# A change to a kernel

A Trainium2 kernel in raw Bass. Each change is traced through the code before it is run; then its result is given, and at the end why.

## The inputs

From the reference program:

~~~python
D_MODEL = 1024
BATCH = 1
SEQ = 256
DEPTH = 2
MEM_LEN = 256
HEAD_DIM = 64
EPS = 1e-6
A_WIDTH = D_MODEL // 2
A_HEADS = A_WIDTH // HEAD_DIM
MOBA_BLOCK = 256
MOBA_TOPK = 3
MOBA_QCHUNK = 64
B_HEADS = 4
B_VW = D_MODEL // 4
B_DV = B_VW // B_HEADS
B_DK = B_DV // 2
B_KW = B_HEADS * B_DK
GATE_RANK = 16
GATE_TEMP = 16.0
GLA_CHUNK = 64
M_WIDTH = D_MODEL // 4
M_HEADS = 4
M_DH = M_WIDTH // M_HEADS
IN_SPLITS = (A_WIDTH, A_WIDTH, A_WIDTH, A_WIDTH,
             B_KW, B_KW, B_VW, B_VW, GATE_RANK,
             M_WIDTH, M_WIDTH)
IN_PROJ = sum(IN_SPLITS)
CHUNK = 64
N_MIXERS = 2
D_FF = 256 * ((8 * D_MODEL // 3 + 255) // 256)
RMS_EPS = 1e-6
L2_EPS = 1e-6
SC_WIDTH = 3
GDN_HEAD_DIM = 128
GDN_K_HEADS = D_MODEL // 128
GDN_V_HEADS = 2 * GDN_K_HEADS
GDN_KEY_DIM = GDN_K_HEADS * GDN_HEAD_DIM
GDN_VAL_DIM = GDN_V_HEADS * GDN_HEAD_DIM
GDN_CONV_WIDTH = 4
GDN_CONV_DIM = 2 * GDN_KEY_DIM + GDN_VAL_DIM
GDN_IN_DIM = GDN_CONV_DIM + GDN_VAL_DIM + 2 * GDN_V_HEADS
def setup_inputs(seed=0):
    out = dict(first_inputs(seed))
    for name, value in second_inputs(seed + 1).items():
        if name != "x":
            out[name + "_2"] = value
    return out
def setup_inputs(seed=0):
    import zlib
    import numpy as np
    out = dict(_drawn_inputs(seed))
    spreads = {}
    factors = {'g_q_moba': 8.0,
     'g_k_moba': 8.0,
     'b_gate_up': 2.892,
     'g_gla_out': 5.729,
     'g_mem': 8.0,
     'g_q_mem': 8.0,
     'g_k_mem': 8.0,
     'gdn_dt_bias_2': 64.0,
     'gdn_norm_w_2': 35.909,
     'gdn_a_log_2': 8.0}
    for name, (base, spread) in spreads.items():
        noise = np.random.default_rng([zlib.crc32(name.encode()), seed]).standard_normal(out[name].shape)
        drawn = base * np.exp(spread * noise) if base else spread * noise
        out[name] = __import__('jax').numpy.asarray(drawn.astype(out[name].dtype))
    for name, factor in factors.items():
        out[name] = (out[name] * factor).astype(out[name].dtype)
    return out
~~~

## The kernel

This version passes the check below. Parts that the changes do not touch are left out, as marked.

~~~python
import math
import numpy as np
import concourse.bass as bass
from concourse import mybir
from contextlib import ExitStack
F32 = mybir.dt.float32
F32R = mybir.dt.float32r
BF16 = mybir.dt.bfloat16
U8 = mybir.dt.uint8
ACT = mybir.ActivationFunctionType
ALU = mybir.AluOpType
AX = mybir.AxisListType
# ... lines 13 to 21 left out
class Chain:
    def __init__(self, eng, sem):
        self.eng, self.sem, self.n = eng, sem, 0
# ... lines 25 to 32 left out
class Signal:
    def __init__(self, sem, base):
        self.sem, self.base = sem, base
    def __call__(self, n):
        return self.sem, self.base + n
class Net:
    def __init__(self, nc, ctx, dram):
# ... lines 40 to 52 left out
        self.x_hi = self.sb("x_hi", [P, KT, T], F32R)
        self.x_lo = self.sb("x_lo", [P, KT, T], F32R)
# ... lines 55 to 74 left out
        self.unit_used = self.sem("unit_used")
        self.act_chain = self.sem("act_chain")
        self.dve_chain = self.sem("dve_chain")
# ... lines 78 to 90 left out
    def columns(self, ap, width=P, side=0):
# ... lines 92 to 103 left out
    def sb(self, name, shape, dt=F32):
        t = self.ctx.enter_context(self.nc.sbuf_tensor(self.prefix + name, shape, dt))
        size = {BF16: 2, U8: 1}.get(dt, 4) * math.prod(shape[1:])
        if size % 64:
            self.ctx.enter_context(self.nc.sbuf_tensor(self.prefix + name + "_end", [P, 64 - size % 64], U8))
        return t
    def scratch_dram(self, name, shape):
        return self.nc.dram_tensor(name, shape, F32, kind="Internal").ap()
    def ps(self, name):
        return self.ctx.enter_context(self.nc.psum_tensor(name, [P, 512], F32))
    def shared_sem(self, name, total=0):
        if name not in self.shared:
            self.shared[name] = [self.sem(name), 0]
        sem, base = self.shared[name]
        self.shared[name][1] += total
        return Signal(sem, base)
    def sem(self, name):
        return self.ctx.enter_context(self.nc.semaphore(name))
class Walk:
    def __init__(self, net, eng, chain_sem=None):
        self.net, self.eng, self.u = net, eng, 0
        self.chain = Chain(eng, chain_sem) if chain_sem is not None else None
    def load(self, dst_dims, src):
        u, net = self.u, self.net
        if u >= RING:
            self.eng.wait_ge(net.unit_used, u - RING + 1)
# ... lines 130 to 141 left out
    def split_hi(self, half=None, half_done=None):
        net, v, act = self.net, self.u, self.eng
# ... lines 144 to 149 left out
        if v >= RING:
            act.wait_ge(net.unit_used, v - RING + 1)
# ... lines 152 to 157 left out
        net, v, dve = self.net, self.u, self.eng
# ... lines 159 to 172 left out
        net, pe = self.net, self.eng
        n = nk * pieces * width
        assert net.sizes[u] == n, (u, net.sizes[u], n)
        hi = net.w_hi[:, u % RING, 0:n].rearrange("p (k c n) -> p k c n", k=nk, c=pieces)
        lo = net.w_lo[:, u % RING, 0:n].rearrange("p (k c n) -> p k c n", k=nk, c=pieces)
# ... lines 178 to 184 left out
    def unit(self, x_hi, x_lo, k0, nk, width, banks, start, stop, pieces=1, quarter=None, ahead=0):
        net, u, pe = self.net, self.u + ahead, self.eng
# ... lines 187 to 193 left out
        if quarter in (None, 3):
            mm.then_inc(net.unit_used, 1)
            self.u += 1
        return mm
    def turned_unit(self, x_hi, x_lo, nk, width, bank, quarter):
        net, u, pe = self.net, self.u, self.eng
        n = nk * width
        assert net.sizes[u] == n, (u, net.sizes[u], n)
        hi = net.w_hi[:, u % RING, 0:n].rearrange("p (k n) -> p k n", k=nk)
        lo = net.w_lo[:, u % RING, 0:n].rearrange("p (k n) -> p k n", k=nk)
# ... lines 204 to 210 left out
        if quarter == 3:
            mm.then_inc(net.unit_used, 1)
            self.u += 1
    def first_units(self, pre, banks):
        net, pe = self.net, self.eng
        for tt in range(TT):
            for h in range(2):
                pe.wait_ge(*pre.lo(pre.groups.index((tt, h)) + 1))
                for q in range(2):
                    if pre.joined and (tt, h, q) == (0, 1, 1):
                        pre.turn(pe, 2)
                        pre.turn(pe, 3)
                    self.unit(net.x_hi, net.x_lo, 4 * h, 4, 512, banks, h == 0, h == 1, quarter=2 * tt + q,
                              ahead=h if tt == 0 else 0)
    def last_units(self, post, parts):
        net, pe = self.net, self.eng
        u = self.u
        for tt in range(TT):
            for n, (x_hi, x_lo, k0, ready) in enumerate(parts):
                if tt == 0:
                    pe.wait_ge(net.w_lo_ready, u + n + 1)
                    if ready is not None:
                        pe.wait_ge(*ready)
                for c in range(2):
                    mm = self.piece(u + n, x_hi, x_lo, k0, 2, 512, 2, tt, c, range(2), net.A[2 * tt + c][:, :],
                                    False, n == len(parts) - 1)
                    if n == len(parts) - 1 and (tt, c) != (1, 1):
                        mm.then_inc(post.bank_done.sem, 1)
                    if n == len(parts) - 1 and (tt, c) == (1, 0) and post.then is not None:
                        post.then.turn(pe, 0)
                        post.then.turn(pe, 1)
                if tt == 1:
# ... lines 243 to 249 stand in the diff
        if self.joined:
            self.groups = [(0, 0), (0, 1), (1, 0), (1, 1)]
        else:
            self.groups = [(0, 0), (1, 0), (0, 1), (1, 1)]
        self.turned = net.shared_sem("pre_turned", 4)
        self.gained = net.shared_sem("pre_gained", 4)
        self.hi = net.shared_sem("pre_x_hi", 4)
        self.lo = net.shared_sem("pre_x_lo", 4)
        self.r_ready = net.shared_sem("pre_r", 1)
        self.x = net.x if x is None else x
        self.x_hi = net.x_hi if x_hi is None else x_hi
        self.x_lo = net.x_lo if x_lo is None else x_lo
        self.banks = [net.G[0], net.G[1], net.M[0], net.M[1]]
    def part(self, m, n):
        tt, h = self.groups[n]
        return m[:, 4 * h:4 * h + 4, tt * P:(tt + 1) * P]
    def turn(self, pe, n):
        tt, h = self.groups[n]
        if self.joined:
            pe.wait_ge(*self.x_ready(n + 1))
        elif self.x_step:
            pe.wait_ge(*self.x_ready(self.x_step * (n // 2 + 1)))
        for k in range(4):
            mm = pe.transpose(self.banks[n][:, k * P:(k + 1) * P],
                              self.x[:, tt, (4 * h + k) * P:(4 * h + k + 1) * P], self.net.ident[:, :])
        mm.then_inc(self.turned.sem, 1)
    def pe(self, pe):
        for n in range(4):
            self.turn(pe, n)
    def round(self, w, n):
        w.eng.wait_ge(*self.gained(n + 1))
        w.eng.activation(self.part(self.x_hi, n), self.y(n), ACT.Copy).then_inc(self.hi.sem, 1)
    def act(self, w):
        for n in range(4):
            self.round(w, n)
    def y(self, n):
        return self.net.tmp[:, n % 2, :].rearrange("p (k t) -> p k t", k=4)
    def gain(self, dve, n):
        tt, h = self.groups[n]
        dve.wait_ge(*self.turned(n + 1))
        if n >= 2:
            dve.wait_ge(*self.lo(n - 1))
        dve.tensor_tensor(self.y(n), self.banks[n][:, :].rearrange("p (k t) -> p k t", k=4),
                          self.g[:, 4 * h:4 * h + 4].unsqueeze(2).to_broadcast([P, 4, P]), ALU.mult)           .then_inc(self.gained.sem, 1)
    def rest(self, dve, n):
        dve.wait_ge(*self.hi(n + 1))
        dve.tensor_tensor(self.part(self.x_lo, n), self.y(n), self.part(self.x_hi, n).bitcast(F32),
                          ALU.subtract).then_inc(self.lo.sem, 1)
    def dve(self, w):
        dve = w.eng
        for n in range(4):
            self.gain(dve, n)
            if n:
                self.rest(dve, n - 1)
        self.rest(dve, 3)
        dve.wait_ge(*self.lo(4))
    def act_r(self, w, r=None):
        act, net = w.eng, self.net
# ... lines 308 to 311 left out
        if r is not None:
            act.activation(r[:, :], net.ss[:, :], ACT.Exp, scale=-0.5).then_inc(self.r_ready.sem, 1)
            act.wait_ge(*self.r_ready(1))
            return
        act.activation(net.r[:, :], net.ss[:, :], ACT.Exp, scale=-0.5).then_inc(self.r_ready.sem, 1)
class Post:
    def __init__(self, net, name, g_row, scale, brow_free):
        self.net, self.g_row, self.scale, self.brow_free = net, g_row, scale, brow_free
        self.then = None
        self.loaded = net.shared_sem("post_brow", 16)
        self.squared = net.shared_sem("post_squared", 4)
        self.half_split = net.shared_sem("post_half_split", 1)
        self.bank_done = net.shared_sem("post_bank", 3)
        self.r_ready = net.shared_sem("post_r", 2)
        self.scaled = net.shared_sem("post_scaled", 4)
        self.x_ready = net.shared_sem("post_x", 4)
# ... lines 328 to 331 left out
    def squares(self, w, tt, c):
        act, net = w.eng, self.net
        if (tt, c) == (1, 1):
            act.wait_ge(net.unit_used, self.end)
# ... lines 336 to 339 left out
    def root(self, w, tt):
        act, net = w.eng, self.net
# ... lines 342 to 345 left out
        act.activation(net.post_r[:, tt:tt + 1], ss, ACT.Exp, scale=-0.5).then_inc(self.r_ready.sem, 1)
    def act(self, w):
        then = self.then
        w.split_hi()
        self.squares(w, 0, 0)
        w.split_hi(0, self.half_split.sem)
        self.squares(w, 0, 1)
        self.root(w, 0)
        w.split_hi(1)
        if then is not None:
            then.round(w, 0)
        self.squares(w, 1, 0)
        if then is not None:
            then.round(w, 1)
        self.squares(w, 1, 1)
        self.root(w, 1)
        if then is not None:
            then.round(w, 2)
            then.round(w, 3)
    def weigh(self, dve, tt, c):
        net, bank = self.net, self.net.A[2 * tt + c][:, :]
# ... lines 367 to 369 left out
    def add(self, dve, tt):
        net = self.net
        dve.wait_ge(*self.r_ready(tt + 1))
        dve.wait_ge(*self.scaled(2 * tt + 2))
        for c in range(2):
            cols = net.x[:, tt, c * 512:(c + 1) * 512]
            dve.scalar_tensor_tensor(out=cols, in0=net.A[2 * tt + c][:, :], scalar=net.post_r[:, tt:tt + 1],
                                     in1=cols, op0=ALU.mult, op1=ALU.add).then_inc(self.x_ready.sem, 1)
    def dve(self, w):
        dve, then = w.eng, self.then
        w.split_lo()
        w.split_lo(0, self.half_split(1))
        dve.wait_ge(*self.loaded(16))
        self.weigh(dve, 0, 0)
        self.weigh(dve, 0, 1)
        self.add(dve, 0)
        if then is not None:
            then.gain(dve, 0)
            then.gain(dve, 1)
            then.rest(dve, 0)
            then.rest(dve, 1)
        w.split_lo(1)
        self.weigh(dve, 1, 0)
        self.weigh(dve, 1, 1)
        self.add(dve, 1)
        if then is not None:
            then.gain(dve, 2)
            then.gain(dve, 3)
            then.rest(dve, 2)
            then.rest(dve, 3)
            dve.wait_ge(*then.lo(4))
        dve.wait_ge(*self.x_ready(4))
class Ffn:
    def __init__(self, net, name, w_gu, w_dn, pre_g, post_row, before, brow_free):
        self.net, self.w_gu, self.w_dn = net, w_gu, w_dn
        self.steps = w_dn.shape[0] // 256
        self.pre = Pre(net, name, pre_g, before)
        self.post = Post(net, name, post_row, 0.5, brow_free)
        self.x_ready = self.post.x_ready
        self.clamped = net.shared_sem("ffn_gate", self.steps)
        self.gated = net.shared_sem("ffn_sigmoid", self.steps)
        self.hidden = net.shared_sem("ffn_hidden", self.steps)
        self.h_turned = net.shared_sem("ffn_h_turned", self.steps)
        self.h_hi = net.shared_sem("ffn_h_hi", self.steps)
        self.h_lo = net.shared_sem("ffn_h_lo", self.steps)
        last = self.steps - 1
        order = [("g", 0, 0), ("g", 0, 1), ("g", 1, 0), ("g", 1, 1), ("d", 0)]
        for j in range(2, last):
            order += [("g", j, 0), ("g", j, 1), ("d", j - 1)]
        order[-1:] = [("g", last, 0), ("g", last, 1), ("d", last - 2), ("d", last - 1), ("d", last)]
        self.order, u0 = order, len(net.sizes)
        self.unit_end = {unit: u0 + n + 1 for n, unit in enumerate(order)}
        net.sizes += [4 * 512] * len(order)
        self.post.end = u0 + len(order)
# ... lines 424 to 433 left out
        for unit in self.order:
# ... lines 435 to 448 left out
        net = self.net
# ... lines 450 to 453 left out
    def turn(self, w, j):
        net, pe = self.net, w.eng
        pe.wait_ge(*self.hidden(j + 1))
        bank = self.turn_bank(j)
        for kk in range(2):
            for tt in range(TT):
                mm = pe.transpose(bank[:, kk * T + tt * P:kk * T + (tt + 1) * P],
                                  self.h[:, tt, kk * P:(kk + 1) * P], net.ident[:, :])
        mm.then_inc(self.h_turned.sem, 1)
    def down(self, w, j):
        net = self.net
        w.eng.wait_ge(*self.h_lo(j + 1))
        w.unit(self.hT_hi, self.hT_lo, 2 * (j % 2), 2, 512, [net.A[0:2], net.A[2:4]], j == 0, False, pieces=2)
    def pe(self, w):
        net, pe = self.net, w.eng
        if not self.pre.joined:
            self.pre.pe(pe)
        w.first_units(self.pre, [[net.A[0]], [net.A[1]]])
        if self.pre.joined:
            pe.wait_ge(*self.pre.gained(4))
        self.gate_up(w, 1, 0)
        self.turn(w, 0)
        self.gate_up(w, 1, 1)
        self.down(w, 0)
        self.turn(w, 1)
        last = self.steps - 1
        for j in range(2, last):
            self.gate_up(w, j, 0)
            self.gate_up(w, j, 1)
            if j < last - 1:
                self.down(w, j - 1)
                self.turn(w, j)
        self.gate_up(w, last, 0)
        self.turn(w, last - 1)
        self.gate_up(w, last, 1)
        self.down(w, last - 2)
        self.turn(w, last)
        w.last_units(self.post, [(self.hT_hi, self.hT_lo, 2 * (j % 2), self.h_lo(j + 1)) for j in (last - 1, last)])
# ... lines 492 to 502 left out
    def act(self, w):
        act = w.eng
        if not self.pre.joined:
            self.pre.act(w)
        w.split_hi()
        self.pre.act_r(w)
        w.split_hi()
        act.wait_ge(*self.pre.r_ready(1))
        self.sigmoid(w, 0)
        for j in range(1, self.steps):
            w.split_hi()
            self.hid_hi(w, j - 1)
            if j < self.steps - 1:
                w.split_hi()
            self.sigmoid(w, j)
            w.split_hi()
        self.hid_hi(w, self.steps - 1)
        self.post.act(w)
    def clamp(self, w, j):
        net, dve = self.net, w.eng
        dve.wait_ge(net.unit_used, self.unit_end["g", j, 1])
# ... lines 524 to 528 left out
        net, dve = self.net, w.eng
# ... lines 530 to 542 left out
    def dve(self, w):
        dve = w.eng
        if not self.pre.joined:
            self.pre.dve(w)
        w.split_lo()
        dve.wait_ge(*self.pre.r_ready(1))
        self.clamp(w, 0)
        w.split_lo()
        self.gate(w, 0)
        for j in range(1, self.steps):
            w.split_lo()
            self.hid_lo(w, j - 1)
            if j < self.steps - 1:
                w.split_lo()
            self.clamp(w, j)
            self.gate(w, j)
            w.split_lo()
        self.hid_lo(w, self.steps - 1)
        self.post.dve(w)
HD = 64
HEADS_A, HEADS_M, HEADS_B = 8, 4, 4
DK_B = 32
RANK = 16
LEVELS = [64, 32, 16, 8, 4, 2, 1]
# ... lines 567 to 573 stand in the diff
    unit:mem:0:2
    unit:mem:0:3
    unit:mem:1:0 rms:x hi:3:0 xpre
    unit:mem:1:1
    unit:mem:1:2
    unit:mem:1:3
    unit:rb:0:0 hi:3:1 lo:3:0
    unit:rb:0:1 evac:mem
    unit:rb:0:2 hi:4:0 hi:4:1
    unit:rb:0:3 evac:rb lo:3:1 norm1:mk turn:rb lo:4:0
# ... lines 584 to 586 left out
    unit:b:0:3 z norm2:mk
    unit:b:1:0 lo:5:1
    unit:b:1:1 decay
    unit:b:1:2
    unit:b:1:3 hi:6:0 hi:6:1 lo:6:0 evac:b hi:7:0 hi:7:1 lo:6:1
    unit:gb:0:0
    unit:gb:0:1
    unit:gb:0:2 kexp turn:qkb
    unit:gb:0:3 evac:gb hi:8:0 hi:8:1 hi:9:0 lo:7:0 lo:7:1
    unit:m:0:0 turn:mk
# ... lines 597 to 624 left out
    unit:va:1:1 turn:qa1 gate2:b
    unit:va:1:2
    unit:va:1:3 turn:ka0 gate2:m hi:16:0 pv:9 evac:va pturn:10 hi:16:1 scores:0
    unit:ga:0:0
    unit:ga:0:1 lo:15:0 turn:ka1
    unit:ga:0:2 pturn:11 gfin
    unit:ga:0:3 lo:15:1 pv:10 pturn:0 hi:17:0 hi:17:1 scores:2 pv:11 pturn:1 join:1 jgate:1
    unit:ga:1:0
    unit:ga:1:1
    unit:ga:1:2 lo:16:0 cturn:2 cturn:3 lo:16:1
    unit:ga:1:3 evac:ga pv:0 pturn:2 pv:1 pturn:3 gate1:a gate_ln gate_exp lo:17:0 scores:4 gate2:a pv:2 pv:3
    out:0:1:0
    out:0:1:1
    out:0:1:2 pturn:4 join:2 hi:18:0 hi:18:1 lo:17:1 pturn:5 scores:6
    out:0:1:3 jgate:2
    out:1:1:0 lo:18:0 lo:18:1
    out:1:1:1 pv:4 pturn:6 cturn:0 pv:5 pturn:7 pv:6 pv:7 join:3 jgate:3 hi:19:0 hi:19:1
    out:0:0:0
    out:0:0:2 cturn:1 hi:20:0
    out:1:1:2
    out:1:1:3 hi:20:1 hi:21:0 hi:21:1 lo:19:0 lo:19:1 lo:20:0 lo:20:1
    out:0:0:1
    out:0:0:3 add:0
# ... lines 648 to 654 stand in the diff
        self.net, self.l, self.x_before, self.name = net, l, (before[0] if l else None), name
        self.w_in, self.w_mem, self.w_out = dram["w_in"][l], dram["w_mem_kv"][l], dram["w_out"][l]
        self.mem_dram = dram["mem"][0].rearrange("(t p) d -> p t d", p=P)
        self.w_gate_up = dram["w_gate_up"][l]
        self.g_gla_row = dram["g_gla_out"][l:l + 1, :]
        self.prev = self.next = None
        self.mem_g = net.vectors("g_mem", l, side=2)
        self.x_g = net.vectors("g_pre", l, side=2)
        self.before = before
# ... lines 664 to 670 stand in the diff
        self.items = [int(x[1]) + one for x in self.steps if x[0] == "scores" for one in range(2)]
        self.misc = [x for x in self.steps if x[0] in ("turn", "z", "pturn", "cturn")]
        self.cturns = [x for x in self.steps if x[0] == "cturn"]
        self.g_uses = [use for x in self.steps for use in self.pair(x)]
        s = lambda n, total: net.shared_sem(f"block_{n}", total)
        self.mem_loaded, self.small_loaded = s("mem_loaded", 16 if l else 0), s("small_loaded", 32)
# ... lines 677 to 684 left out
        self.maxed = s("maxed", len(self.items))
        self.probs = s("probs", len(self.items))
# ... lines 687 to 695 left out
        self.cat_lo = s("cat_lo", 4)
        self.x_ready = s("x", 2)
# ... lines 698 to 703 left out
        self.u_out = len(net.sizes) - 4
    def tensors(self, net):
# ... lines 706 to 710 left out
        self.cat = net.sb("cat", [P, TT, D])
# ... lines 712 to 719 left out
        self.decay = net.sb("decay", [P, T])
# ... lines 721 to 725 left out
        self.r_mem = net.sb("r_mem", [P, TT])
        self.mx, self.nm = net.sb("mx", [P, 12, 2]), net.sb("nm", [P, 12, 2])
        self.rs, self.rr = net.sb("rs", [P, 2, 12]), net.sb("rr", [P, 2, 12])
        with ExitStack() as alias:
            keep, net.ctx = net.ctx, alias
            self.mem_hi = net.sb("mem_hi", [P, KT, T], F32R)
            self.mem_lo = net.sb("mem_lo", [P, KT, T], F32R)
            net.ctx = keep
        self.QE = net.sb("QE", [P, 8, T])
        self.KE = net.sb("KE", [P, 8, T])
        self.src = {"mk": (self.y["mem"][:, :, 0:256], 4), "qm": (self.y["m"][:, :, 0:256], 4),
                    "qa": (self.y["qa"][:, :, :], 8), "ka": (self.y["ka"][:, :, :], 8),
                    "gla": (self.cat[:, :, 512:768], 4)}
        self.gate_src = {"b": (self.y["gb"][:, :, :], self.gate[:, :, 512:768]),
# ... lines 740 to 746 stand in the diff
    def pair(self, step):
        if step[0] == "levels":
            return [("level", 2 * int(step[1]) + one, step[2]) for one in range(2)]
        if step[0] == "scores":
            return [("score", int(step[1]) + one) for one in range(2)]
# ... lines 752 to 756 left out
    def item_no(self, n):
        return self.items.index(n)
    def pool(self, pool):
        net = self.net
        if self.x_before is not None:
            pool.wait_ge(*self.prev.misc_done(len(self.misc)))
            pool.dma_start(self.cat[:, :, :], self.mem_dram).then_inc(self.mem_loaded.sem, 16)
        if self.x_before is not None:
            pool.wait_ge(*self.prev.cat_part(4))
        pool.dma_start(self.w_gate[:, :], self.w_gate_up).then_inc(self.small_loaded.sem, 16)
        pool.dma_start(self.g_gla[:, :], self.g_gla_row.partition_broadcast(P)).then_inc(self.small_loaded.sem, 16)
    def sp(self, w):
        def cols(m, rows, at, width):
            return m[rows[0]:rows[1], at:at + width].rearrange("(k p) n -> p k n", p=P)
        for step in self.steps:
# ... lines 772 to 776 left out
            elif step[1] == "mem":
                if self.prev is None:
                    half = (slice(None), slice(None), slice(h * 512, (h + 1) * 512))
                    w.eng.dma_start(self.cat[half], self.mem_dram[half]).then_inc(w.net.mem_halves[h], 16)
# ... lines 781 to 790 left out
    def pe(self, w):
        net, pe = self.net, w.eng
        ident = net.ident
        def take_misc(step):
            n = self.misc_no(step)
            if n >= 2 and self.misc[n - 2][0] == "cturn":
                pe.wait_ge(*self.cat_lo(self.cturns.index(self.misc[n - 2]) + 1))
# ... lines 798 to 800 left out
        def take_g(use):
            n = self.g_no(use)
            if n >= 2:
                before = self.g_uses[n - 2]
                if before[0] == "level":
                    pe.wait_ge(*self.levels_in(self.level_no(before)))
                elif before[1] >= HEADS_A:
                    pe.wait_ge(*self.probs(self.item_no(before[1]) + 1))
                else:
                    pe.wait_ge(*self.maxed(self.item_no(before[1]) + 1))
            return net.G[n % 2]
        for step in self.steps:
            kind = step[0]
            if kind == "mempre" and self.prev is None:
                pe.wait_ge(net.mem_halves[0], 16)
                self.mempre.turn(pe, 0)
                self.mempre.turn(pe, 1)
# ... lines 818 to 828 stand in the diff
                    pe.wait_ge(net.params, 16 * net.late_loads)
                    for side in range(2):
                        mm = pe.transpose(net.A[2][:, side * P:(side + 1) * P], net.rows[:, side, :], ident[:, :])
                    mm.then_inc(net.rows_turned, 1)
                self.xpre.pe(pe)
            elif kind == "unit":
                c, h, q = step[1], int(step[2]), int(step[3])
                i = 2 * self.evacs.index(c)
                if h == 0 and q % 2 == 0:
                    if i == 2 and q == 0 and self.prev is None:
                        pe.wait_ge(net.cols_ready, 2)
                    if i + q // 2 > 2 and (c != "rb" or q == 0):
                        pe.wait_ge(*self.evacuated(i + q // 2 - 2))
                    elif i + q == 0 and self.x_before is not None:
                        pe.wait_ge(*self.x_before(1))
                banks = [[net.A[i % 3]], [net.A[(i + 1) % 3]]]
                if c == "mem":
                    pe.wait_ge(*self.mempre.lo(self.mempre.groups.index((q // 2, h)) + 1))
                    w.unit(self.mem_hi, self.mem_lo, 4 * h, 4, 512, banks, h == 0, h == 1, quarter=q)
                elif c == "rb":
                    if q == 0:
                        pe.wait_ge(*self.xpre.lo(4))
                    w.turned_unit(net.x_hi, net.x_lo, KT, RANK, banks[0][0], q)
# ... lines 852 to 855 left out
            elif kind == "turn":
# ... lines 857 to 861 left out
                elif y == "rb":
                    pe.wait_ge(*self.xpre.r_ready(1))
# ... lines 864 to 875 left out
            elif kind == "z":
                bank = take_misc(step)
                pe.wait_ge(*self.misc_free(self.misc_no(("turn", "rb")) + 1))
# ... lines 879 to 927 left out
            elif kind == "scores":
                heads = [(use[1], take_g(use)) for use in self.pair(step)]
                if heads[0][0] < HEADS_A:
                    pair, qT, kT = heads[0][0] // 2, self.qaT, self.kaT
                    pe.wait_ge(*self.misc_free(self.misc_no(("turn", f"qa{pair // 2}")) + 1))
                    pe.wait_ge(*self.misc_free(self.misc_no(("turn", f"ka{pair // 2}")) + 1))
                    spans = [(0, P), (P, T)]
                else:
                    pe.wait_ge(*self.misc_free(self.misc_no(("turn", "qm")) + 1))
# ... lines 937 to 945 left out
            elif kind == "pturn":
# ... lines 947 to 949 left out
                pe.wait_ge(*self.probs(i + 1))
# ... lines 951 to 954 left out
            elif kind == "pv":
                n = int(step[1])
                i = self.item_no(n)
                pe.wait_ge(*self.misc_free(self.misc_no(("pturn", step[1])) + 1))
# ... lines 959 to 964 left out
                if n < HEADS_A:
                    pe.wait_ge(*self.evacuated(2 * self.evacs.index("va") + 2))
# ... lines 967 to 977 left out
            elif kind == "cturn":
# ... lines 979 to 981 left out
                for kk in range(2):
                    for tt in range(TT):
                        k = 2 * grp + kk
                        mm = pe.transpose(bank[:, kk * T + tt * P:kk * T + (tt + 1) * P],
                                          self.cat[:, tt, k * P:(k + 1) * P], ident[:, :])
                mm.then_inc(self.misc_done.sem, 1)
            elif kind == "out":
                c, h, q = (int(x) for x in step[1:4])
                if h == 1:
                    pe.wait_ge(*self.cat_lo(2))
# ... lines 992 to 995 left out
                else:
                    pe.wait_ge(*self.cat_lo(3 if q % 2 == 0 and c == 0 else 4))
# ... lines 998 to 1001 left out
    def act(self, w):
        net, act = self.net, w.eng
        for step in self.steps:
            kind = step[0]
            if kind == "mempre" and self.prev is None:
# ... lines 1007 to 1014 stand in the diff
                    act.activation(net.cols[:, 0:2, :], net.A[2][:, 0:2 * P], ACT.Copy).then_inc(net.cols_ready, 1)
                    act.wait_ge(net.cols_ready, 2)
                self.xpre.act(w)
# ... lines 1018 to 1023 stand in the diff
                assert w.u == self.u0 + int(step[1])
                w.split_hi(int(step[2]))
            elif kind == "evac":
                c = step[1]
                i = 2 * self.evacs.index(c)
                act.wait_ge(net.unit_used, self.unit_end(c))
                if c == "b":
                    act.wait_ge(*self.xpre.r_ready(1))
                if c == "rb":
# ... lines 1033 to 1036 left out
                r = self.r_mem if c == "mem" else net.r
# ... lines 1038 to 1040 left out
            elif kind == "norm1":
# ... lines 1042 to 1101 left out
            elif kind == "scores":
                for use in self.pair(step):
# ... lines 1104 to 1117 left out
                    ins.then_inc(self.probs.sem, 1)
    def unit_end(self, c):
        n = self.u0
        for step in self.steps:
            if step[0] == "unit" and step[3] == "3":
                n += 1
                if step[1] == c and (step[2] == "1" or c in ("gb", "rb")):
                    return n
    def dve(self, w):
        net, dve = self.net, w.eng
        for step in self.steps:
            kind = step[0]
            if kind == "mempre" and self.prev is None:
                self.mempre.gain(dve, 0)
                self.mempre.gain(dve, 1)
                w.split_lo()
                self.mempre.rest(dve, 0)
                self.mempre.rest(dve, 1)
                self.mempre.gain(dve, 2)
                self.mempre.gain(dve, 3)
                self.mempre.rest(dve, 2)
# ... lines 1139 to 1146 stand in the diff
                self.xpre.dve(w)
            elif kind == "rms" and step[1] == "x":
                w.chain.mark(dve.memset(self.ones[:, :], 1.0))
                w.chain(dve.memset(self.att[:, :, :, :], 0.0))
            elif kind == "lo":
                assert w.u == self.u0 + int(step[1])
                w.split_lo(int(step[2]))
            elif kind == "norm1":
# ... lines 1155 to 1158 left out
                if y != "gla":
                    c = {"mk": "mem", "qm": "m"}.get(y, y)
# ... lines 1161 to 1167 left out
                dve.tensor_reduce(self.ssh[:, i, 0:n].rearrange("p (t h) -> p t h", t=TT),
                                  sq.rearrange("p t (h d) -> p t h d", d=HD), AX.X, ALU.add)\
# ... lines 1170 to 1182 left out
            elif step == ("turn", "rb"):
                m = self.misc_no(step)
                dve.wait_ge(*self.evacuated(2 * self.evacs.index("rb") + 2))
# ... lines 1186 to 1203 left out
            elif kind == "spread":
                dve.wait_ge(*self.b_exp(1))
                dve.wait_ge(*self.misc_free(self.misc_no(("turn", "qkb")) + 1))
# ... lines 1207 to 1250 left out
            elif kind == "gfin":
                dve.wait_ge(*self.normed(self.norms.index("gla") + 1))
# ... lines 1253 to 1280 left out
            elif kind == "join":
# ... lines 1282 to 1286 left out
                dve.wait_ge(*self.probs(i0 + 4))
# ... lines 1288 to 1304 left out
            elif kind == "cturn":
# ... lines 1306 to 1308 left out
                dve.tensor_tensor(self.catT_lo[g][:, 2 * g:2 * g + 2, :], net.M[m % 2][:, :],
                                  self.catT_hi[g][:, 2 * g:2 * g + 2, :].bitcast(F32), ALU.subtract)\
                   .then_inc(self.cat_lo.sem, 1)
            elif kind == "add":
                c = int(step[1])
                dve.wait_ge(net.unit_used, self.u_out + 3 + c)
# ... lines 1315 to 1319 left out
                ins.then_inc(self.x_ready.sem, 1)
class Conv:
    def __init__(self, net, name, dram, gain, before, brow_free):
        self.net = net
        s = lambda n: net.shared_sem(f"{name}_{n}")
        self.w_in, self.w_out = dram["sc_w_in_2"][0], dram["sc_w_out_2"][0]
        g = dram["norm_g_2"][0]
        self.pre = Pre(net, name, gain(g[2]), before)
        self.post = Post(net, name, g[3], 1.0, brow_free)
        self.x_ready = self.post.x_ready
        taps = dram["sc_conv_w_2"][0]
        self.width = taps.shape[0]
        self.taps = net.columns(taps.rearrange("j (k p) -> (j k) p", p=P))
        self.c_out, self.cv, self.b_out = s("c_out"), s("cv"), s("b_out")
        self.cv_turned, self.b_turned = s("cv_turned"), s("b_turned")
        self.tapped = s("tapped")
        self.y, self.y_hi_ready, self.y_lo_ready = s("y"), s("y_hi"), s("y_lo")
        self.u0 = len(net.sizes)
        net.sizes += [4 * 512] * 16
        self.post.end = self.u0 + 16
        steps = "unit:c:0:0 unit:c:0:1 c:0 unit:v:0:0 unit:v:0:1 cv:0 unit:b:0:0 turncv:0 unit:b:0:1 b:0 " \
                "unit:c:1:0 turnb:0 mul:0 unit:c:1:1 c:1 unit:v:1:0 unit:v:1:1 cv:1 unit:b:1:0 turncv:1 " \
                "unit:b:1:1 b:1 turnb:1 mul:1 out"
        self.steps = [tuple(x.split(":")) for x in steps.split()]
        self.chunks = [("c", 0), ("v", 0), ("b", 0), ("c", 1), ("v", 1), ("b", 1)]
# ... lines 1345 to 1363 left out
    def pe(self, w):
        net, pe = self.net, w.eng
        if not self.pre.joined:
            self.pre.pe(pe)
        for step in self.steps:
            kind = step[0]
            if kind == "unit":
                n = self.chunks.index((step[1], int(step[2])))
                h = int(step[3])
                if n == 0:
                    if h == 0:
                        w.first_units(self.pre, [[bank] for bank in self.banks(0)])
                    continue
                if n >= 2 and h == 0:
                    what, half = self.chunks[n - 2]
                    sem, per = {"c": (self.c_out, 1), "v": (self.cv, 1), "b": (self.b_out, 1)}[what]
                    pe.wait_ge(*sem(half + 1))
                b0, b1 = self.banks(n)
                w.unit(net.x_hi, net.x_lo, 4 * h, 4, 512, [[b0], [b1]], h == 0, h == 1)
            elif kind in ("turncv", "turnb"):
                half = int(step[1])
                src, banks, sem, ready = (self.cvs, net.G, self.cv_turned, self.cv) if kind == "turncv" \
                    else (self.b, net.M, self.b_turned, self.b_out)
                pe.wait_ge(*ready(half + 1))
                if half:
                    pe.wait_ge(*self.y(2))
                else:
                    pe.wait_ge(*self.pre.lo(4))
                for pair in range(2):
                    for kk in range(2):
                        for tt in range(TT):
                            k = 2 * pair + kk
                            mm = pe.transpose(banks[pair][:, kk * T + tt * P:kk * T + (tt + 1) * P],
                                              src[:, tt, k * P:(k + 1) * P], net.ident[:, :])
                    mm.then_inc(sem.sem, 1)
            elif kind == "out":
                pe.wait_ge(*self.cv(2))
                pe.wait_ge(*self.b_out(2))
                for h in range(2):
                    pe.wait_ge(*self.y_lo_ready(h + 1))
                    w.unit(self.y_hi, self.y_lo, 2 * h, 2, 512, [net.A[0:2], net.A[2:4]], h == 0, False, pieces=2)
                w.last_units(self.post, [(self.y_hi, self.y_lo, 2 * h, self.y_lo_ready(h + 1)) for h in (2, 3)])
    def act(self, w):
        net, act = self.net, w.eng
        if not self.pre.joined:
            self.pre.act(w)
        for step in self.steps:
            kind = step[0]
            if kind == "unit":
                w.split_hi()
                if step == self.steps[0]:
                    self.pre.act_r(w)
                    act.wait_ge(*self.pre.r_ready(1))
            elif kind in ("c", "b"):
                half = int(step[1])
                n = self.chunks.index((kind, half))
                act.wait_ge(net.unit_used, self.u0 + 2 * (n + 1))
# ... lines 1421 to 1452 left out
    def dve(self, w):
        net, dve = self.net, w.eng
        if not self.pre.joined:
            self.pre.dve(w)
        for step in self.steps:
# ... lines 1458 to 1460 left out
            elif kind == "cv":
                half = int(step[1])
                n = self.chunks.index(("v", half))
                dve.wait_ge(net.unit_used, self.u0 + 2 * (n + 1))
# ... lines 1465 to 1627 left out
class Gdn:
    def __init__(self, net, name, dram, gain, before, brow_free):
        self.net, self.name = net, name
        s = lambda n: net.shared_sem(f"{name}_{n}")
# ... lines 1632 to 1635 left out
        self.x_ready = self.post.x_ready
# ... lines 1637 to 1674 left out
        self.steps = [tuple(x.split(":")) for x in GDN_ORDER]
# ... lines 1676 to 1684 left out
        if step[0] in ("qk", "ot"):
# ... lines 1686 to 1702 left out
        self.before = net.sb("gd_before", [P, P])
# ... lines 1704 to 1708 left out
            o_hi, o_lo = (net.sb(f"gd_o_{n}", [P, GV // 2, T], F32R) for n in ("hi", "lo"))
# ... lines 1710 to 1723 left out
        self.S = self.MT
        self.qs = self.Tm
    def pool(self, pool):
        net = self.net
# ... lines 1728 to 1758 left out
        for step in self.steps:
# ... lines 1760 to 1796 left out
    def take(self, eng, step):
        b = self.half_of(step)
        before = self.uses[b][:self.uses[b].index(step)]
        if before:
            by = self.released_by(before[-1])
            if by == "ot":
                eng.wait_ge(*self.o_lo_ready(int(before[-1][1]) + 1))
            elif by == "k_min":
                eng.wait_ge(*self.k_min(self.kks.index(before[-1][1:3]) + 1))
            else:
                sem = {"dve": self.bank_dve, "act": self.bank_act}[by][b]
                eng.wait_ge(*sem([self.released_by(x) for x in before].count(by)))
# ... lines 1809 to 1818 left out
        net, pe = self.net, w.eng
# ... lines 1820 to 1822 left out
        for step in self.steps:
# ... lines 1824 to 1942 left out
        net = self.net
# ... lines 1944 to 2032 left out
    def act(self, w):
        net, act = self.net, w.eng
        if not self.pre.joined:
            self.pre.act(w)
        for step in self.steps:
            kind = step[0]
            if kind == "first":
                w.split_hi()
                self.pre.act_r(w)
                act.wait_ge(*self.pre.r_ready(1))
# ... lines 2043 to 2046 left out
            elif kind == "evac":
# ... lines 2048 to 2051 left out
                else:
                    act.wait_ge(net.unit_used, self.u0 + (2 * n + 1 if n else 2))
# ... lines 2054 to 2093 left out
            elif kind == "conv":
# ... lines 2095 to 2097 left out
                if n >= 2:
                    before = self.silus[n - 2]
                    if before[0][0] == "v":
                        act.wait_ge(*self.bank_act[part](self.reads(("vt",) + before)))
                    else:
                        act.wait_ge(*self.l2(self.norms.index(("norm",) + before) + 1))
# ... lines 2104 to 2193 left out
        net, act = self.net, w.eng
# ... lines 2195 to 2248 left out
        net, dve = self.net, w.eng
        if not self.pre.joined:
            self.pre.dve(w)
        for step in self.steps:
# ... lines 2253 to 2406 left out
        net, dve = self.net, w.eng
# ... lines 2408 to 2455 left out
def program(nc, dram, out, only=None):
    with ExitStack() as ctx:
        net = Net(nc, ctx, dram)
        x_in, out_t = dram["x"][0].rearrange("(t p) d -> p t d", p=P), out[0].rearrange("(t p) d -> p t d", p=P)
        phases, before, brow_free = [], (net.x_in, 1, "columns"), None
        def gain(ap):
            return net.columns(ap.rearrange("(k p) -> k p", p=P))
        plan = only or ["block0", "block1", "ffn00", "conv", "ffn01", "ffn10", "gdn", "ffn11"]
        for what in plan:
# ... lines 2465 to 2489 left out
            before = (ph.x_ready, 1, "columns" if what.startswith("block") else "tokens")
            phases.append(ph)
        net.late_loads = len(net.row_loads[0])
        block = ctx.enter_context(nc.Block())
        @block.sync
        def _(sp):
# ... lines 2496 to 2498 left out
            for n in range(4):
                sp.wait_ge(*before[0](n + 1))
# ... lines 2501 to 2581 left out
def kernel(**inputs):
# ... lines 2583 to 2586 left out
    for name in INPUTS:
        arrays[f"in_{name}"] = np.ascontiguousarray(inputs[name])
        dram[name] = nc.dram_tensor(f"in_{name}", arrays[f"in_{name}"].shape, F32, kind="ExternalInput").ap()
# ... lines 2590 to 2592 left out
~~~

## The check

Each version is built for the chip and then run in the instruction-level simulator with its race detector on. The run must end, and the outputs must be finite and agree with the reference within bounds. A version can fail by a data race, a semaphore race, a deadlock, NaN or inf, wrong values, a read of memory that it has not written, or a refusal by the build. The simulator fills memory that was never written with NaN and refuses most reads of bytes that still belong to an earlier tile. The race detector takes semaphore waits and drains, with what follows from them, as order. Queue order serves between TensorE's matmuls and transposes, except in the row-tile case below; on another engine it does not order a compute instruction's write after an earlier compute instruction's read, whatever the distance. It also counts as data races, when nothing orders them, two engines on one PSUM bank and 32-partition quadrant, reads included; two matmuls from different row tiles of one tiling mode into one bank and quadrant; and two Pool instructions in which different Q7 cores both read or both write the same 16 partitions, the cores being counted from each operand's start partition. A wait on an engine's compute instruction covers its earlier compute instructions. Most reads of SBUF or PSUM bytes last written under another tensor's name are refused, padding included.

## Change 1, to the kernel above

~~~diff
--- before.py
+++ after.py
@@ -243,7 +243,7 @@
                     mm.then_inc(net.unit_used, 1)
         self.u += len(parts)
 class Pre:
-    def __init__(self, net, name, g, before, x=None, x_hi=None, x_lo=None):
+    def __init__(self, net, name, g, before, x=None, x_hi=None, x_lo=None, root=True):
         self.net, self.g = net, g
         self.x_ready, self.x_step, self.x_by = before
         self.joined = self.x_by == "tokens"
@@ -567,7 +567,90 @@
 CLAMP = -43.0
 CHUNKS = {"b": (2048, 512), "gb": (2560, 256), "rb": (2816, 16), "m": (2832, 512), "qa": (0, 512), "ka": (512, 512),
           "va": (1024, 512), "ga": (1536, 512)}
-BLOCK_ORDER = """
+FIRST_ORDER = """
+    mempre rms:mem hi:2:0 hi:2:1 lo:2:0 lo:2:1
+    unit:mem:0:0
+    unit:mem:0:1
+    unit:mem:0:2
+    unit:mem:0:3
+    unit:mem:1:0 rms:x hi:3:0 xpre
+    unit:mem:1:1
+    unit:mem:1:2
+    unit:mem:1:3
+    unit:rb:0:0 hi:3:1 lo:3:0
+    unit:rb:0:1 evac:mem
+    unit:rb:0:2 hi:4:0 hi:4:1
+    unit:rb:0:3 evac:rb lo:3:1 norm1:mk turn:rb lo:4:0
+    unit:b:0:0
+    unit:b:0:1
+    unit:b:0:2 hi:5:0 lo:4:1 hi:5:1 lo:5:0
+    unit:b:0:3 z norm2:mk
+    unit:b:1:0 lo:5:1
+    unit:b:1:1 decay
+    unit:b:1:2
+    unit:b:1:3 hi:6:0 hi:6:1 lo:6:0 evac:b hi:7:0 hi:7:1 lo:6:1
+    unit:gb:0:0
+    unit:gb:0:1
+    unit:gb:0:2 kexp turn:qkb
+    unit:gb:0:3 evac:gb hi:8:0 hi:8:1 hi:9:0 lo:7:0 lo:7:1
+    unit:m:0:0 turn:mk
+    unit:m:0:1 hi:9:1
+    unit:m:0:2
+    unit:m:0:3 spread lo:8:0 gate1:b lo:8:1
+    unit:m:1:0
+    unit:m:1:1 levels:0:0
+    unit:m:1:2
+    unit:m:1:3 evac:m lo:9:0
+    unit:qa:0:0 gate1:m norm1:qm
+    unit:qa:0:1 lo:9:1
+    unit:qa:0:2 hi:10:0 hi:10:1 hi:11:0 hi:11:1 levels:0:1 lo:10:0 lo:10:1
+    unit:qa:0:3 hi:12:0
+    unit:qa:1:0
+    unit:qa:1:1
+    unit:qa:1:2 levels:0:2
+    unit:qa:1:3 hi:12:1 lo:11:0 glav:0 norm2:qm lo:11:1 glav:1 levels:1:0 turn:qm evac:qa hi:13:0 lo:12:0
+    unit:ka:0:0 norm1:qa
+    unit:ka:0:1
+    unit:ka:0:2
+    unit:ka:0:3 hi:13:1 hi:14:0 levels:1:1 norm2:qa
+    unit:ka:1:0
+    unit:ka:1:1
+    unit:ka:1:2 levels:1:2
+    unit:ka:1:3 lo:12:1 lo:13:0 hi:14:1 glav:2 glav:3 evac:ka scores:8
+    unit:va:0:0
+    unit:va:0:1
+    unit:va:0:2 gcopy pturn:8 lo:13:1 turn:qa0 hi:15:0 hi:15:1 norm1:gla norm1:ka
+    unit:va:0:3 pturn:9 pv:8 scores:10 norm2:gla norm2:ka lo:14:0 lo:14:1
+    unit:va:1:0
+    unit:va:1:1 turn:qa1 gate2:b
+    unit:va:1:2
+    unit:va:1:3 turn:ka0 gate2:m hi:16:0 pv:9 evac:va pturn:10 hi:16:1 scores:0
+    unit:ga:0:0
+    unit:ga:0:1 lo:15:0 turn:ka1
+    unit:ga:0:2 pturn:11 gfin
+    unit:ga:0:3 lo:15:1 pv:10 pturn:0 hi:17:0 hi:17:1 scores:2 pv:11 pturn:1 join:1 jgate:1
+    unit:ga:1:0
+    unit:ga:1:1
+    unit:ga:1:2 lo:16:0 cturn:2 cturn:3 lo:16:1
+    unit:ga:1:3 evac:ga pv:0 pturn:2 pv:1 pturn:3 gate1:a gate_ln gate_exp lo:17:0 scores:4 gate2:a pv:2 pv:3
+    out:0:1:0
+    out:0:1:1
+    out:0:1:2 pturn:4 join:2 hi:18:0 hi:18:1 lo:17:1 pturn:5 scores:6
+    out:0:1:3 jgate:2
+    out:1:1:0 lo:18:0 lo:18:1
+    out:1:1:1 pv:4 pturn:6 cturn:0 pv:5 pturn:7 pv:6 pv:7 join:3 jgate:3 hi:19:0 hi:19:1
+    out:0:0:0
+    out:0:0:2 cturn:1 hi:20:0
+    out:1:1:2
+    out:1:1:3 hi:20:1 hi:21:0 hi:21:1 lo:19:0 lo:19:1 lo:20:0 lo:20:1
+    out:0:0:1 next:turn:0 next:turn:1 next:gain:0 next:gain:1 next:hi:0 next:hi:1 next:lo:0 next:lo:1
+    out:0:0:3 add:0
+    out:1:0:0
+    out:1:0:1 next:turn:2 next:turn:3 next:gain:2 next:gain:3 next:hi:2 next:hi:3 next:lo:2 next:lo:3 lo:21:0 lo:21:1
+    out:1:0:2
+    out:1:0:3 add:1
+""".split()
+SECOND_ORDER = """
     mempre rms:mem hi:2:0 hi:2:1 lo:2:0 lo:2:1
     unit:mem:0:0
     unit:mem:0:1
@@ -648,7 +731,7 @@
     out:1:0:0
     out:1:0:1 lo:21:0 lo:21:1
     out:1:0:2
-    out:1:0:3 add:1 nextmem
+    out:1:0:3 add:1
 """.split()
 class Block:
     def __init__(self, net, name, l, dram, gain, before):
@@ -664,7 +747,7 @@
         self.head_g = {y: net.vectors(f"g_{k}", l, HD)
                        for y, k in (("qa", "q_moba"), ("ka", "k_moba"), ("qm", "q_mem"), ("mk", "k_mem"))}
         self.b_gate = net.vectors("b_gate_up", l)
-        self.steps = [tuple(x.split(":")) for x in BLOCK_ORDER]
+        self.steps = [tuple(x.split(":")) for x in (SECOND_ORDER if l else FIRST_ORDER)]
         self.norms = [x[1] for x in self.steps if x[0] == "norm1"]
         self.evacs = [x[1] for x in self.steps if x[0] == "evac"]
         self.gates = [x[1] for x in self.steps if x[0] == "gate1"]
@@ -740,7 +823,8 @@
                          "m": (self.y["m"][:, :, 256:512], self.gate[:, :, 768:1024]),
                          "a": (self.y["ga"][:, :, :], self.gate[:, :, 0:512])}
         n = self.name
-        self.mempre = Pre(net, f"{n}_mem", self.mem_g, (self.mem_loaded, 0, "columns"), self.cat, self.mem_hi, self.mem_lo)
+        self.mempre = Pre(net, f"{n}_mem", self.mem_g, (self.mem_loaded, 0, "columns"), self.cat, self.mem_hi, self.mem_lo,
+                          self.prev is None)
         self.xpre = Pre(net, n, self.x_g, self.before)
         self.catT_hi = [net.x_hi, net.x_hi, self.mem_hi, self.mem_hi]
         self.catT_lo = [net.x_lo, net.x_lo, self.mem_lo, self.mem_lo]
@@ -818,11 +902,14 @@
                 pe.wait_ge(net.mem_halves[1], 16)
                 self.mempre.turn(pe, 2)
                 self.mempre.turn(pe, 3)
-            elif kind == "nextmem" and self.next is not None:
-                pe.wait_ge(*self.cat_lo(4))
-                pe.wait_ge(*self.probs(len(self.items)))
+            elif step[0:2] == ("next", "turn") and self.next is not None:
+                n = int(step[2])
                 pe.wait_ge(*self.next.mem_loaded(16))
-                self.next.mempre.pe(pe)
+                if n < 2:
+                    pe.wait_ge(*self.probs(len(self.items)))
+                else:
+                    pe.wait_ge(*self.cat_lo(4))
+                self.next.mempre.turn(pe, n)
             elif kind == "xpre":
                 pe.wait_ge(*self.mempre.gained(4))
                 if self.prev is None:
@@ -1007,8 +1094,10 @@
                 w.split_hi()
                 self.mempre.act(w)
                 w.split_hi()
-            elif kind == "nextmem" and self.next is not None:
-                self.next.mempre.act(w)
+            elif step[0:2] == ("next", "hi") and self.next is not None:
+                if step[2] == "0":
+                    act.wait_ge(net.unit_used, self.u_out + 2)
+                self.next.mempre.round(w, int(step[2]))
             elif kind == "xpre":
                 if self.prev is None:
                     act.wait_ge(net.rows_turned, 2)
@@ -1018,6 +1107,8 @@
             elif kind == "rms":
                 if step[1] == "mem":
                     self.mempre.act_r(w, self.r_mem)
+                elif step[1] == "mem":
+                    self.r_mem = self.prev.r_mem
                 else:
                     self.xpre.act_r(w)
             elif kind == "hi":
@@ -1139,8 +1230,10 @@
                 self.mempre.rest(dve, 3)
                 dve.wait_ge(*self.mempre.lo(4))
                 w.split_lo()
-            elif kind == "nextmem" and self.next is not None:
-                self.next.mempre.dve(w)
+            elif step[0:2] == ("next", "gain") and self.next is not None:
+                self.next.mempre.gain(dve, int(step[2]))
+            elif step[0:2] == ("next", "lo") and self.next is not None:
+                self.next.mempre.rest(dve, int(step[2]))
             elif kind == "xpre":
                 if self.prev is None:
                     dve.wait_ge(net.cols_ready, 2)
~~~

### Trace

1. The hunks, in order.
- `Pre.__init__` gains `root=True`.
- `FIRST_ORDER` is added; its tail has `next:*` steps in `out:0:0:1` and `out:1:0:1`.
- `SECOND_ORDER` is the old list without `nextmem`.
- `self.steps` picks a list by `l`.
- `mempre` passes `self.prev is None` as `root`.
- PE: `nextmem` becomes `next:turn:n` (banks G0, G1, M0, M1).
- ACT: `next:hi:n` writes mem_hi after a wait on `unit_used`.
- ACT: a second `elif step[1] == "mem"` under `rms`.
- DVE: `next:gain:n` (net.tmp) and `next:lo:n` (mem_lo).

2. `root`. Does anything use it? The printed body after the signature is unaltered: `self.r_ready = net.shared_sem("pre_r", 1)` still books one for every Pre. On ACT, `if step[1] == "mem": self.mempre.act_r(w, self.r_mem)` still runs in both blocks, so the new `elif` is never reached. One increment is booked and one made, so the later bases of `pre_r` remain correct. An odd leftover, but consistent.

3. Step parsing. New steps are 3-tuples such as ("next","turn","0"). `misc`, `cturns`, `items`, `norms` and `evacs` filter by `x[0]`, so "next" enters none of them. `unit_end` tests `step[0] == "unit"` first. The SP dispatch at 772-776 is left out; 3-tuples such as `hi:2:0` already pass through it. Block 1 loses only `nextmem`, which its `self.next is None` made idle.

4. Groups. `before` is "columns", so `joined` is False and groups are (0,0),(1,0),(0,1),(1,1). n=0,1 give columns 0:4 of mem_hi/mem_lo, and n=2,3 give 4:8. Banks are n → G0, G1, M0, M1.

5. PE turns 0 and 1. Source bytes: cat is filled by the Pool DMA after `prev.misc_done(len(self.misc))`, whose last increment is cturn:1, earlier on PE. PE then waits `mem_loaded(16)`. No cycle: the DMA needs only steps already issued. Are G0 and G1 free? `probs(len(self.items))` is 12, the last exp of the last scores; the max reads precede those exps. Earlier DVE reads are behind `cat_lo(4)` too, since the `out` branch waits `cat_lo(3 if q % 2 == 0 and c == 0 else 4)`, which is 4 for out:0:0:1, just ahead of turn 0.

6. PE turns 2 and 3. The last misc uses are pturn:7 and cturn:1, one on each M bank. PE waits `misc_free` of pturn:7 in pv:7. For cturn:1, `cat_lo(4)` is the DVE subtract that reads the bank, and it follows the ACT copy into catT_hi. Both M banks are released.

7. Does mem_hi lose live data? `catT_hi` 2 and 3 are mem_hi 4:8, read by the h=1 out units. The sequence of quarter-3 steps is out:0:1:3, out:1:1:3, out:0:0:3, out:1:0:3, so `unit_used` reads u_out+1, +2, +3, +4; `add` agrees with `u_out + 3 + c`. ACT's wait at next:hi:0 is u_out+2, which is out:1:1:3 complete. The remaining out units have h=0 and groups 0, 1, held in x_hi/x_lo. Writes at 4:8 (n=2,3) come later on ACT, so they follow that wait as well.

8. QE and KE take the freed addresses of mem_hi and mem_lo (8 KiB per partition each). Columns 0:4 were thus last QE/KE data. Their PE readers in the level steps precede out:1:1:3, so the u_out+2 wait covers them; DVE accesses precede gain 0, and ACT waits `gained(1)`. The next PE readers are block 1's mem units, under the mem_hi and mem_lo names, each after its own part is rewritten: `mempre.lo(index+1)` guards each. No foreign-name read.

9. mem_lo writes. `rest(n)` waits `hi(n+1)`; ACT had waited u_out+2 before that increment, so the ordering carries to DVE.

10. net.tmp within the sequence. gain0 writes slot 0 and gain1 slot 1. hi0, hi1 read after gained 1, 2; rest0, rest1 after hi 1, 2. gain2 waits lo(1) and gain3 waits lo(2), each implying the ACT read is over. Before gain0, `turned(1)` follows PE's `cat_lo(4)`, so earlier DVE work up to cturn:1 is ordered.

11. Engine walk for a cycle.
- DVE: gain0, gain1, rest0, rest1, add:0 (u_out+3), gain2, gain3, rest2, rest3, lo:21, add:1 (u_out+4).
- ACT: hi:21, the u_out+2 wait, rounds 0 to 3.
- PE: out:0:0:1, turns 0 and 1, out:0:0:3, out:1:0:0, out:1:0:1, turns 2 and 3, out:1:0:2, out:1:0:3.

PE waits on no gain here. Unit 19 is out:1:0 (16 input units come before out), so lo:21 serves block 1 and delaying it starves no unit of this block. No cycle.

12. Removed wait: `Pre.dve` ended with `dve.wait_ge(*self.lo(4))`. Question: can block 1's xpre.gain write tmp before mempre's rest2/rest3 reads are ordered? Slot 0: xpre.turn follows unit:mem:1:0 on PE, which waited lo(3), so `turned(1)` covers rest2. Slot 1: rest3 is lo(4), and PE waits on that count first at unit:mem:1:2, after xpre. `x_ready(1)` for n=1 is add:0, before rest3. Those two counts alone do not close it. On DVE, however, `rms:x` precedes `xpre` and issues `w.chain(dve.memset(self.att...))`. The chain has its own semaphore and count; a wait on that memset covers earlier DVE instructions, rest3 among them. The body at 25-32 is left out; its waiting is inferred from the name and the separate `mark`.

13. Block 1 reuse of G and M: xpre waits `mempre.gained(4)` before its turns, so all four gains have read their banks. `pre_turned`, `pre_gained`, `pre_x_hi` and `pre_x_lo` each have one incrementing engine and four increments per Pre, in construction order, so no two increments can satisfy one wait wrongly.

14. PSUM: turns go to G and M while accumulation stays in A, so the zero regions differ, as the Trainium skill's PSUM page defines them per bank and quadrant.

15. Weighing. No certain fault appears. The riskiest access is xpre's gain of slot 1 after rest3, closed by the chained memset in `rms:x`, with a left-out class body. The early mem_hi overwrite is closed by the u_out+2 wait. The unused `root` and unreachable `elif` leave the arithmetic alone. The forecast is that the version passes.

Verdict before the run: it passes the check (chance of passing: 85 in 100).

### Result

The version failed with a data race.

~~~text
RaceCondition: Single-core race (core 0)
READ(x) without proper synchronization with prior op WRITE(x) which is DVE instruction #207, but this READ is only synchronized with DVE instructions through #202.
Prior Instruction I-4017 : DVE TensorTensor wait:S[unit_used]>=20 out=[dt.float32@x_set+512:[[2048, 128], [1, 512]]] in=[dt.float32@A2_set:[[512, 128], [1, 512]], dt.float32@x_set+512:[[2048, 128], [1, 512]]] op=AluOpType.add  update:S[dve_chain]++1
Current Instruction I-1390 : ACT Activation out=[dt.bfloat16@scratch_set:[[1024, 128], [1, 1024]], dt.float32@small_set:[[16, 128], [1, 1]]] in=[dt.float32@x_set:[[2048, 128], [1, 1024]], 0, 1, 0] func=ActivationFunctionType.Square  update:S[act_chain]++1
~~~

## Trying a fix

The ACT `Square` (I-1390) reads `x[:, 0, 0:1024]`, while DVE #207 (I-4017), `add:1` of block 0 waiting `unit_used>=20`, writes `x[:, 0, 512:1024]`. ACT is ordered only through DVE #202. The old `nextmem` stood after `add:1`, so ACT's wait on any `gained` count covered the add. The change puts all `next:gain` steps before `add:1`, in `out:0:0:1` and `out:1:0:1`, and `rms:x` calls `xpre.act_r` before `xpre.act`. Nothing else orders that read. ACT needs both counts of block 0's `x_ready`; waiting at `rms:x` keeps the early turns, whereas moving `next:gain` would undo them. The split also dropped DVE's closing wait `lo(4)` between `rest(3)` reading `tmp` slot 1 and xpre's `gain(1)` rewriting it; a likely chain wait stands there, but `lo(4)` is restored as well.

~~~diff
--- before.py
+++ after.py
@@ -1111,4 +1111,6 @@
                     self.r_mem = self.prev.r_mem
                 else:
+                    if self.x_before is not None:
+                        act.wait_ge(*self.x_before(2))
                     self.xpre.act_r(w)
             elif kind == "hi":
@@ -1238,4 +1240,5 @@
                 if self.prev is None:
                     dve.wait_ge(net.cols_ready, 2)
+                dve.wait_ge(*self.mempre.lo(4))
                 self.xpre.dve(w)
             elif kind == "rms" and step[1] == "x":
~~~

`x_before(2)` is reached only by `add:1`, and a wait on it covers every earlier DVE write of `x`. The adds need block 0's last out units and splits that ACT has already issued, so no cycle arises. The `lo(4)` wait counts DVE's own earlier increments and cannot block. No count or space changes. The remaining risk is another order that the late `nextmem` gave to a left-out line. Chance of passing: 85 in 100.

The patched version passed the check.

The run confirms that the race on `x` is gone. The patch cures it; nothing was run on a chip. The `lo(4)` wait may be redundant. "moving `next:gain` would undo them" is false: PE's turns wait on no `gained` count, so only the early gains and what follows them would be lost. ACT now holds `hi:3:0` behind `add:1`.

## Why change 1 failed

The rule comes from the check: a wait on an engine's compute instruction covers its compute instructions up to that one, and no later one. Before the change, the place of `nextmem` after `add:1` protected the squares, through the wait in `round`.

A chip would be exposed too: the Trainium skill's architecture overview calls engines independent and unsynchronised access to one memory a real hazard. Stale values on a chip: not run.

The trace in hindsight. Step 12 was too narrow. It looked only at the removed `dve.wait_ge(*self.lo(4))` and asked about `tmp` on DVE. It never asked what ACT's `gained` waits had covered while they sat after `add:1`.

Step 11 wrote the decisive order, with `add:1` after rest3, yet used it only to look for a cycle. Step 13 checked the xpre turns for their banks only; PE guards their read of `x` by `x_ready(self.x_step * (n // 2 + 1))`. The other reader of `x`, ACT's `self.xpre.act_r(w)` at `rms:x`, was not visited. `rms:x` stands before `xpre` in the list, and `SECOND_ORDER` gives ACT no printed DVE wait after `add:1` before it; that was visible beforehand.

Step 15 was therefore wrong to find no certain fault, to forecast a pass and to name xpre's gain of slot 1 as the riskiest access. Step 2 noted the unreachable `elif` and rightly found the `pre_r` count consistent; the patched version passed with both left as they were. Step 12's closing of slot 1 rested on an inferred chain wait. The patched version adds a wait of its own there, so its pass does not test that inference.

To carry over. When producer steps are moved ahead of another write on the same engine, list every access on other engines to the bytes of that write that was ordered after it only through a wait on the moved steps, and check that each is still ordered after it, by a wait of its own or through another engine's.
